# A change to a kernel

A Trainium2 kernel in raw Bass for eight cores. Each change is traced through the code before it is run; then its result is given, and at the end why.

## The inputs

From the reference program:

~~~python
D_MODEL = 1024
BATCH = 2
SEQ = 8192
DEPTH = 1
POOL_WIDTH = D_MODEL // 2
POOL_WINDOWS = (2, 4, 8, 16)
N_POOL_GROUPS = len(POOL_WINDOWS)
POOL_GROUP = POOL_WIDTH // N_POOL_GROUPS
ATTN_WIDTH = D_MODEL // 2
N_HEADS = 4
HEAD_DIM = ATTN_WIDTH // (2 * N_HEADS)
V_DIM = 2 * HEAD_DIM
Q_BLOCK = 128
N_BRANCHES = 2
D_FF = 4 * D_MODEL
IN_WIDTH = POOL_WIDTH + 2 * ATTN_WIDTH + N_HEADS * V_DIM + N_BRANCHES * D_MODEL
EPS = 1e-6
def setup_inputs(seed: int = 0) -> dict:
    key = jax.random.key(seed)
    ks = jax.random.split(key, 20)
    f32 = jnp.float32
    nrm = lambda k, shape, s: (jax.random.normal(k, shape, f32) * s).astype(f32)
    return {
        "x": nrm(ks[0], (BATCH, SEQ, D_MODEL), 1.0),
        "norm1_g": 1.0 + nrm(ks[1], (DEPTH, D_MODEL), 0.05),
        "w_in": nrm(ks[2], (DEPTH, D_MODEL, IN_WIDTH), D_MODEL ** -0.5),
        "gate_b": nrm(ks[3], (DEPTH, N_BRANCHES * D_MODEL), 0.02),
        "pool_w": nrm(ks[4], (DEPTH, N_POOL_GROUPS, POOL_GROUP, POOL_GROUP), POOL_GROUP ** -0.5),
        "pool_scale": 1.0 + nrm(ks[5], (DEPTH, POOL_WIDTH), 0.05),
        "q_norm_g": 1.0 + nrm(ks[6], (DEPTH, HEAD_DIM), 0.05),
        "k_norm_g": 1.0 + nrm(ks[7], (DEPTH, HEAD_DIM), 0.05),
        "lambda_q1": nrm(ks[8], (DEPTH, HEAD_DIM), 0.1),
        "lambda_k1": nrm(ks[9], (DEPTH, HEAD_DIM), 0.1),
        "lambda_q2": nrm(ks[10], (DEPTH, HEAD_DIM), 0.1),
        "lambda_k2": nrm(ks[11], (DEPTH, HEAD_DIM), 0.1),
        "subln_g": 1.0 + nrm(ks[12], (DEPTH, V_DIM), 0.05),
        "w_branch_a": nrm(ks[13], (DEPTH, POOL_WIDTH, D_MODEL), POOL_WIDTH ** -0.5),
        "w_branch_b": nrm(ks[14], (DEPTH, N_HEADS * V_DIM, D_MODEL), (N_HEADS * V_DIM) ** -0.5),
        "w_out": nrm(ks[15], (DEPTH, D_MODEL, D_MODEL), D_MODEL ** -0.5),
        "norm2_g": 1.0 + nrm(ks[16], (DEPTH, D_MODEL), 0.05),
        "w_ff1": nrm(ks[17], (DEPTH, D_MODEL, D_FF), D_MODEL ** -0.5),
        "w_ff2": nrm(ks[18], (DEPTH, D_FF, D_MODEL), D_FF ** -0.5),
    }
~~~

## The kernel

This version passes the check below. Parts that the changes do not touch are left out, as marked.

~~~python
import math
from contextlib import ExitStack
import numpy as np
import concourse.bass as bass
import concourse.mybir as mybir
from concourse.bass_utils import run_bass_kernel_spmd
from concourse.alu_op_type import AluOpType as ALU
F32 = mybir.dt.float32
BF16 = mybir.dt.bfloat16
U8 = mybir.dt.uint8
AF = mybir.ActivationFunctionType
D = 1024
# ... lines 13 to 15 left out
EPS = 1e-6
# ... lines 17 to 20 left out
NG = 16
# ... lines 22 to 35 left out
    def toks(self, off, n, count, name=""):
        first = self.tok(off, n, name)
        more = [Tok(name) for _ in range(count - 1)]
        for t in more:
            t.r = dict(first.r)
            self.regs.append((off, off + n, t))
        return [first] + more
    def tok(self, off, n, name=""):
        new = Tok(name)
        keep = []
        for lo, hi, o in self.regs:
            if lo < off + n and off < hi:
                o.dead = True
                for ins in ([o.w] if o.w is not None else []) + list(o.r.values()):
                    cur = new.r.get(ins.stream)
                    if cur is None or cur.idx < ins.idx:
                        new.r[ins.stream] = ins
                if not (off <= lo and hi <= off + n):
                    keep.append((lo, hi, o))
            else:
                keep.append((lo, hi, o))
        keep.append((off, off + n, new))
        self.regs = keep
        return new
class Ins:
    __slots__ = ("eng", "fn", "waits", "stream", "idx", "signal")
    def __init__(self, eng, fn, stream):
        self.eng = eng
        self.fn = fn
        self.waits = []
        self.stream = stream
        self.idx = None
        self.signal = False
class Prog:
# ... lines 70 to 78 left out
    def emit(self, eng, fn, reads=(), writes=(), stream=None):
# ... lines 80 to 82 left out
        st = self.streams.setdefault(sname, [])
        ins.idx = len(st)
# ... lines 85 to 108 left out
        for sn, d in need.items():
            d.signal = True
            wd[sn] = d.idx
            ins.waits.append(d)
# ... lines 113 to 120 left out
    def finalize(self, nc, sems, final_waits):
        val = {}
        for sname, st in self.streams.items():
# ... lines 124 to 133 left out
        def run(eng):
# ... lines 135 to 141 left out
            for d in final_waits.get(eng, ()):
                e.wait_ge(sems[d.stream], val[id(d)])
        return run
def I(name, *a, **k):
    return lambda e: getattr(e, name)(*a, **k)
# ... lines 147 to 149 left out
    def get(self, n):
        n = (n + 63) // 64 * 64
        for r in self.ranges:
            if r[1] - r[0] >= n:
                o = r[0]
                r[0] += n
                return o
        raise RuntimeError(f"arena OOM for {n}: {self.ranges}")
SCRATCH = 8192
ARENA_BYTES = 212736 + 16384 - SCRATCH
GB = 8256
VS = 130
def build_nc():
    nc = bass.Bass("TRN2", target_bir_lowering=False, dynamic_dma_scratch_size=SCRATCH)
    def din(name, shape):
        return nc.dram_tensor(name, shape, F32, kind="ExternalInput").ap()
# ... lines 166 to 184 left out
    x1s = nc.dram_tensor("x1s", [2048, D], F32, kind="Internal").ap()
    def dbf(name, shape):
        return nc.dram_tensor(name, shape, BF16, kind="Internal").ap()
# ... lines 188 to 193 left out
    hsp = dbf("hsp", [NG * 128, 1024])
    P = Prog()
    M = Mem()
    es = ExitStack()
    with es:
        arena = es.enter_context(nc.sbuf_tensor("arena", [128, ARENA_BYTES], U8))
# ... lines 200 to 206 stand in the diff
        def view(off, shape, dt):
            esz = 4 if dt == F32 else 2
            n = 1
            for d_ in shape:
                n *= d_
            v = arena[:, off:off + n * esz].bitcast(dt)
            if len(shape) == 2:
                return v.rearrange("p (a b) -> p a b", b=shape[1])
            if len(shape) == 1:
                return v
            return v.rearrange("p (a b c) -> p a b c", b=shape[1], c=shape[2])
        def bank(i):
            return psum[:, 512 * i:512 * (i + 1)]
        tb = [Tok(f"bank{i}") for i in range(8)]
# ... lines 221 to 230 left out
        Q0 = A0.get(16384)
        T0 = A0.get(0)
# ... lines 233 to 235 left out
        small = view(o_small, [128], F32)
        biasv = view(o_bias, [NDIST * 16], F32)
        R = [KV0 + 4 * GB * i for i in range(4)]
        t_const = Tok("const"); t_small = Tok("small"); t_bias = Tok("bias"); t_tri = Tok("tri")
        t_g1c = Tok("g1c"); t_lamc = Tok("lamc")
        o_cst = KV0 + 9 * GB
        cstv = view(o_cst, [384], F32)
        t_cst = M.tok(o_cst, 1536, "cst")
        t_warm = Tok("warm")
        P.emit("dve", I("memset", small[:, 92:93], 1.0), writes=[t_warm])
# ... lines 246 to 251 stand in the diff
        KTg = [view(KV0 + g * GB, [4, 512], BF16) for g in range(NG)]
        Vg = [view(KV0 + g * GB + 4096, [4, 4 * VS], BF16) for g in range(NG)]
        QT = [view(Q0 + 4096 * s, [4, 512], BF16) for s in range(4)]
# ... lines 255 to 257 left out
        o_wm = [T0, T0 + 8192, T0 + 16384]
        o_hT = [T0 + 24576, T0 + 32768]
        o_xs = [T0 + 40960 + 4096 * i for i in range(3)]
        o_hb = [T0 + 53248, T0 + 55296]
        o_sq = [T0 + 57344, T0 + 58368, T0 + 68608]
# ... lines 263 to 269 stand in the diff
        t_hT = [M.toks(o, 8192, 4, "hT") for o in o_hT]
        sqs = [view(o, [512], BF16) for o in o_sq]; t_sq = [M.tok(o, 1024, "sq") for o in o_sq]
# ... lines 272 to 274 left out
        t_sc = [Tok(f"sc{i}") for i in range(8)]
# ... lines 276 to 311 left out
        def norm_pieces(srcs):
            NA, NB_ = [], []
# ... lines 314 to 346 left out
        t_hsp = [Tok(f"hsp{g}") for g in range(NG)]
# ... lines 348 to 350 left out
        def proj_pieces(g):
# ... lines 352 to 377 left out
            def v_piece(r):
                def piece():
                    flush_pend(1 if r == 0 else 0)
                    if r == 2:
                        P.emit("sync", I("dma_start", out=hsp[g * 128:(g + 1) * 128, :].rearrange("p (k t) -> p k t", t=128),
                                         in_=hT[:, :, 0:128]), reads=[th[0]], writes=[t_hsp[g]], stream="shs")
                    bi = 5 + r % 2
# ... lines 385 to 391 stand in the diff
                return piece
            def k_piece(h):
                def piece():
                    bi = kqb()
# ... lines 396 to 402 stand in the diff
            def q_piece():
                bi = kqb()
                for h in range(4):
# ... lines 406 to 412 stand in the diff
                def piece():
                    fn()
# ... lines 415 to 426 left out
        t_stg = [[M.tok(o + 8192 * hk, 8192, "stg") for hk in range(2)] for o in stg_off]
        stgv = [view(o, [8, 512], F32) for o in stg_off]
        def load_wm(i, hk):
            P.emit("sync", I("dma_start", out=stgv[i][:, hk * 4:hk * 4 + 4, :],
                             in_=w_qkv[i * 128:(i + 1) * 128, hk * 2048:(hk + 1) * 2048].rearrange("p (k c) -> p k c", c=512)),
                   writes=[t_stg[i][hk]], stream=f"lws{i}{hk}")
        def conv_wm(i, w_, hk, eng, ks=range(4)):
            for kc in [4 * hk + k for k in ks]:
# ... lines 435 to 454 stand in the diff
        lamv = view(o_lam, [256], F32)
        t_lam = M.tok(o_lam, 1024, "lam")
        o_subg = T0 + 69632
        subgv = view(o_subg, [128], F32)
        t_subg = M.tok(o_subg, 512, "subg")
# ... lines 460 to 495 left out
        def both(*fns):
            def f():
                for fn in fns:
                    fn()
            return f
# ... lines 501 to 515 left out
        for g in range(NG):
# ... lines 517 to 519 left out
            if g == 0:
                L1 = pa_ld[-4:]
                A[0] = both(NA[2], A[0], L1[0], L1[1])
                A[1] = both(NA[3], A[1], NB_[2], lambda: conv_wm(1, wk, 0, "act"), lambda: load_wm(2, 0), L1[2])
                A[2] = both(A[2], NB_[3], lambda: conv_wm(1, wk, 1, "dve", (0, 1)), lambda: conv_wm(1, wk, 1, "act", (2, 3)))
                A[5] = both(A[5], L1[3], lambda: load_wm(2, 1))
# ... lines 526 to 533 stand in the diff
                NA, NB_ = N1, B1
                if g == 2 or g == 3:
                    NA = NA + [NH[g - 2]]; NB_ = NB_ + [NHB[g - 2]]
# ... lines 537 to 548 left out
        o_hT3 = T0 + 16384
# ... lines 550 to 553 left out
        NPT = 3
        o_pl = [T0 + 55424, T0 + 56448]
        o_PT = [T0 + 49280 + 2048 * i for i in range(NPT)]
        o_Oev = T0 + 57472
# ... lines 558 to 564 stand in the diff
        on = view(o_on, [4, 128], BF16)
        Oev = view(o_Oev, [4, 2, 129], F32)
# ... lines 567 to 570 left out
        t_t = M.tok(o_t, 2048, "t"); t_o = M.tok(o_o, 2048, "o"); t_on = M.tok(o_on, 1024, "on")
        t_Oev = M.tok(o_Oev, 4160, "Oev")
        t_rz = Tok("rz"); t_ssq = Tok("ssq"); t_rs = Tok("rs")
# ... lines 574 to 598 left out
        T = {}
        def lazy(name, off, n):
# ... lines 601 to 607 stand in the diff
        uT = view(o_uT, [4, 144], F32)
        sb_ = [view(o, [4, 144], F32) for o in o_s]
        pooled_ = [view(o, [512], BF16) for o in o_pl]
        dq = []
        wp = view(o_wp, [4, 128], BF16); gbv = view(o_gb, [16], F32); corrv = view(o_corr, [4, 16], F32)
        ring = [view(o, [4096], BF16) for o in o_ring]
        merged = view(o_merged, [8, 512], BF16)
        xr = [view(o, [512], F32) for o in o_xr]
        t_x1d = [[Tok("x1d") for _ in range(4)] for _ in range(4)]
        wu3 = view(o_gt[0], [8, 512], BF16)
        def load_small():
            T["wp"] = M.tok(o_wp, 1024, "wp")
            P.emit("sync", I("dma_start", out=view(o_wp, [512], BF16), in_=wpb), reads=[t_pcp], writes=[T["wp"]], stream="lsm")
# ... lines 621 to 642 stand in the diff
                       reads=[t_wch[n], t_pcab], writes=[t], stream=f"rg{k}")
            elif kind == "wo":
# ... lines 645 to 665 stand in the diff
        def G(mms, fin, gap=1, pre=None):
            return dict(mms=mms, fin=fin, gap=gap, pre=pre)
        def grp_halo(g):
            st = {}
            def mk(kc):
                def f():
                    if kc == 0:
                        st["b"] = pick()
                    P.emit("pe", I("matmul", bank(st["b"])[:, 0:256], lhsT=wu3[:, kc, g * 128:(g + 1) * 128], rhs=hTh[:, kc, :],
                                   start=(kc == 0), stop=(kc == 7)), reads=[T["wu"], t_hTh], writes=[tb[st["b"]]])
                return f
# ... lines 677 to 680 left out
        def grp_u(s, g, wuv, wtok, after=None):
            st = {}
            def mk(kc):
                def f():
# ... lines 685 to 692 stand in the diff
                t_uT = lazy("uT", o_uT, 2304)
                t_s = [lazy(f"s{i}", o_s[i], 2304) for i in range(2)]
# ... lines 695 to 717 left out
                def pooled():
# ... lines 719 to 721 left out
                    P.emit("dve", I("scalar_tensor_tensor", out=pooled_[g % 2].rearrange("p (b t) -> p b t", t=128), in0=cur[:, :, 16:144],
                                    scalar=1.0 / POOL_W[g], in1=uT[:, :, 16:144], op0=ALU.mult, op1=ALU.subtract),
                           reads=[tcur, t_uT], writes=[t_pl])
# ... lines 725 to 735 stand in the diff
                flush_dq()
# ... lines 737 to 739 left out
            def fin():
                t = lazy("mixed", o_mixed, 4096)
                if inattn[0]:
                    P.emit("dve", I("tensor_scalar", out=mixed[:, g, :], in0=bank(st["b"]), scalar1=small[:, 24 + g:25 + g], scalar2=None,
                                    op0=ALU.mult), reads=[tb[st["b"]], t_small], writes=[t])
# ... lines 745 to 752 stand in the diff
            def mk(kc):
# ... lines 754 to 765 stand in the diff
                P.emit("act", I("activation", out=gts[gi], in_=bank(st["b"]), func=AF.Tanh, scale=0.5,
                                bias=gbv[:, br * 8 + fo:br * 8 + fo + 1]),
# ... lines 768 to 773 left out
        def grp_br(s, fo, br):
            st = {}
            gi = (fo % 2) * 2 + br
            def mk(j):
                def f():
# ... lines 779 to 785 stand in the diff
                    else:
                        rhs, tr = onT[:, s % 2, j * 512:(j + 1) * 512], t_onS[s % 2]
                    P.emit("pe", I("matmul", bank(st["b"]), lhsT=ring[k][:, c0:c0 + 128], rhs=rhs, start=(j == 0), stop=(j == 3)),
                           reads=[T[f"ring{k}"], tr], writes=[tb[st["b"]]])
                return f
            def fin():
                P.emit("dve", I("scalar_tensor_tensor", out=gts[gi], in0=gts[gi], scalar=1.0, in1=bank(st["b"]), op0=ALU.add, op1=ALU.mult),
                       reads=[tb[st["b"]]], writes=[T[f"gt{gi}"]])
                if br == 1:
                    yb_done[s] += 1
# ... lines 796 to 826 stand in the diff
                return f
            def fin():
# ... lines 829 to 842 stand in the diff
            return G([mk(kc) for kc in range(8)], fin)
        def F3(s, after_gates=None):
            out = []
            for fo in range(9):
                if fo < 8:
                    out += [grp_gate(s, fo, 0), grp_gate(s, fo, 1, after_gates if fo == 7 else None)]
                if fo > 0:
                    out += [grp_br(s, fo - 1, 0), grp_br(s, fo - 1, 1)]
            return out
        def F4(s):
# ... lines 853 to 880 stand in the diff
                if cur_g[0] is None:
                    if prio:
                        prio.pop(0)()
                        ready[0] = pe_ns[0] + 850
# ... lines 885 to 892 stand in the diff
                    if cur_g[0]["pre"]:
                        cur_g[0]["pre"]()
                        ready[0] = pe_ns[0] + 850
                        return
                g = cur_g[0]
                g["mms"][cur_g[1]]()
                cur_g[1] += 1
                pe_ns[0] += 216
                budget -= 1
                if cur_g[1] == len(g["mms"]):
                    cur_g[0] = None
                    g["fin"]()
                    ready[0] = pe_ns[0] + (850 if g["gap"] == 1 else 1700)
                    return
        order = [(s, h) for s in (3, 2, 1, 0) for h in range(4)]
        tiles = []
        for idx, (s, h) in enumerate(order):
# ... lines 910 to 926 left out
        NT = len(tiles)
        ptc = [0]
        sc_ = [0]
        def emit_qk(tl):
# ... lines 931 to 942 left out
            c0 = 256 * i0
            bc = bcol(d, r, h)
            rd = [tb[2 * sp + 1]] + ([tb[2 * sp]] if i0 < 2 else [])
            tl["mark"] = Tok("mark")
# ... lines 947 to 957 stand in the diff
            last = tl.get("last", False)
            for i in range(i0, 4):
                g = 4 * s + i - d
                for c in range(2):
                    a = i * 2 + c
                    ob = bank(4 + a // 3)[:, 129 * (a % 3):129 * (a % 3) + 129]
                    P.emit("pe", I("matmul", ob, lhsT=PT[pt][:, a * 128:(a + 1) * 128], rhs=Vg[g][:, r, h * VS:h * VS + 129],
# ... lines 965 to 1010 stand in the diff
            heads_done[s] += 1
            onstate[0] = None
            bi = pick()
            b7 = bank(bi).bitcast(BF16)
            for i in range(4):
                P.emit("pe", I("transpose", out=b7[:, i * 128:(i + 1) * 128], in_=on[:, i, :], identity=ident),
                       reads=[t_on, t_const], writes=[tb[bi]])
            P.emit("dve", I("tensor_copy", out=onT[:, s % 2, h * 512:(h + 1) * 512], in_=b7[:, 0:512]),
                   reads=[tb[bi]], writes=[t_onS[s % 2]])
# ... lines 1020 to 1024 left out
        def load_w(which, q, j):
            tl_, o_, src, tok, sn = ((t_w1, o_w1, w1_b, t_pc1, 0), (t_w2, o_w2, w2_b, t_pc2, 4))[which]
            if tl_[q] is None:
                tl_[q] = M.tok(o_[q], 16384, f"w{which}{q}")
            P.emit("sync", I("dma_start", out=view(o_[q] + j * 4096, [2048], BF16), in_=src[q * 128:(q + 1) * 128, j * 2048:(j + 1) * 2048]),
                   reads=[tok], writes=[tl_[q]], stream=f"lf{sn + q}")
        LAG = 2
        hooks = {}
        def at(i, fn):
            hooks.setdefault(i, []).append(fn)
        starts = [i for i, t_ in enumerate(tiles) if t_.get("first")]
        ends = [i for i, t_ in enumerate(tiles) if t_.get("last")]
        for idx, (s, h) in enumerate(order):
            e = ends[idx]
# ... lines 1039 to 1048 stand in the diff
                at(22 + 12 * n + q, lambda n=n, q=q: fold_mul(n, q))
        assert not early
# ... lines 1051 to 1053 left out
        def prep3():
            load_small()
# ... lines 1056 to 1078 stand in the diff
                for g in first_yb:
                    g["nb"] = ends[eidx] + 18
# ... lines 1081 to 1085 left out
        for q in range(4):
            base = ends[7] if q < 2 else ends[11]
            for j in range(4):
# ... lines 1089 to 1095 stand in the diff
        o_ost = [T0 + 32768, T0 + 63488]
        xn = [view(o, [1024], F32) for o in o_xn]
        hb3 = [view(o, [1024], BF16) for o in o_hb3]
        g2bv = view(o_g2, [1024], F32)
        rl = [view(o, [512], F32) for o in o_rl]
        ost = [view(o, [1024], F32) for o in o_ost]
        o_aT = Q0
# ... lines 1103 to 1108 stand in the diff
        def load_g2():
            T["g2"] = M.tok(o_g2, 4096, "g2")
            P.emit("sync", I("dma_start", out=g2bv, in_=g2b), writes=[T["g2"]], stream="ld_g2")
        def p3b_norm(n, s):
            d = n % 2
            LD, NA, NB_ = [], [], []
            for blk in range(4):
# ... lines 1116 to 1123 left out
                def pa(blk=blk, st=st, ld=ld):
# ... lines 1125 to 1128 left out
                    tx = T[f"xn{kx}"]; th = lazy(f"hb3{k}", o_hb3[k], 2048)
                    g2v, g2k = (g2t, "g2t") if n == 0 else (g2bv, "g2")
                    ss = small[:, 8 + c:9 + c]
                    P.emit("act", I("activation", out=hb3[k], in_=xn[kx], func=AF.Square, accum_out=ss),
                           reads=[tx], writes=[th, t_sc[c]])
# ... lines 1134 to 1141 stand in the diff
                    norm_B(hb3[k], T[f"hb3{k}"], h2Ts[d][:, :, blk * 128:(blk + 1) * 128], [t_h], nb())
                LD.append(ld)
                NA.append(pa)
                NB_.append(pb)
            return LD, NA, NB_
# ... lines 1147 to 1153 stand in the diff
        BUD = {3: 1, 2: 2, 1: 3, 0: 4}
        for i in range(NT):
# ... lines 1156 to 1167 stand in the diff
            if g is None:
                if prio:
# ... lines 1170 to 1174 left out
                    g["pre"]()
            for k in range(cur_g[1], len(g["mms"])):
# ... lines 1177 to 1202 stand in the diff
        finals = {}
        def p3b_comp(n, s):
# ... lines 1205 to 1246 left out
        for n, s in enumerate((3, 2, 1, 0)):
            A = p3b_comp(n, s)
            if n + 1 < 4:
# ... lines 1250 to 1256 stand in the diff
            else:
                for a in A:
# ... lines 1259 to 1305 left out
    blk = np.kron(np.eye(2, dtype=np.float32), np.ones((64, 64), np.float32))
# ... lines 1307 to 1357 left out
~~~

## The check

Each version is built for the chip and then run in the instruction-level simulator with its race detector on. The run must end, and the outputs must be finite and agree with the reference within bounds. A version can fail by a data race, a semaphore race, a deadlock, NaN or inf, wrong values, a read of memory that it has not written, or a refusal by the build. The simulator fills memory that was never written with NaN and refuses most reads of bytes that still belong to an earlier tile.

## Change 1, to the kernel above

~~~diff
--- before.py
+++ after.py
@@ -200,7 +200,7 @@
         psum = es.enter_context(nc.psum_tensor("psum", [128, 4096], F32))
         stream_names = list(ENGS) + ["ld_c0", "ld_c1", "ld_cp", "ldx0", "ldx1", "ldx2", "lws00", "lws01", "lws10", "lws11", "lws20", "lws21", "shs",
                                      "pcab", "pco", "pcp", "pc1", "pc2", "fst0", "fst1", "fwr0", "fwr1", "lxr2", "lxr3", "lsm", "lwu", "lht", "rg0", "rg1", "rg2",
-                                     "lxr0", "lxr1", "ldn0", "ldn1", "ldn2", "ldn3", "sx0", "sx1", "sx2", "sx3", "ldo0", "ldo1",
+                                     "lxr0", "lxr1", "lxr4", "lxr5", "lht0", "ldn0", "ldn1", "ldn2", "ldn3", "sx0", "sx1", "sx2", "sx3", "sx4", "sx5", "ldo0", "ldo1",
                                      "so0", "so1", "ld_g2", "ld_g1", "ld_sg"] + [f"lf{i}" for i in range(8)]
         sems = {n: es.enter_context(nc.semaphore(n)) for n in stream_names}
         block = es.enter_context(nc.Block())
@@ -246,6 +246,7 @@
         P.emit("act", I("activation", out=small[:, 93:94], in_=small[:, 92:93], func=AF.Ln), reads=[t_warm], writes=[t_warm])
         def first_consts():
             P.emit("sync", I("dma_start", out=cstv, in_=cst), writes=[t_cst], stream="ld_cp")
+            LD[1]()
             P.emit("sync", I("dma_start", out=small[:, 24:38], in_=smalls), writes=[t_small, t_g1c], stream="ld_c0")
             for i, o_, t_ in ((0, o_ident, t_const), (2, o_blk, t_const), (1, o_tri, t_tri)):
                 P.emit("dve", I("tensor_copy", out=view(o_, [128], BF16), in_=cstv[:, 128 * i:128 * (i + 1)]), reads=[t_cst], writes=[t_])
@@ -263,7 +264,7 @@
         o_lnr = [T0 + 59392, T0 + 61440]
         o_hTh = T0 + 63488
         wv, wk, wq = [view(o, [8, 512], BF16) for o in o_wm]
-        t_wm = [M.tok(o, 8192, "wm") for o in o_wm]
+        t_wm = [M.toks(o, 8192, 8, "wm") for o in o_wm]
         xs = [view(o, [1024], F32) for o in o_xs]; t_xs = [M.tok(o, 4096, "xs") for o in o_xs]
         hbs = [view(o, [1024], BF16) for o in o_hb]; t_hb = [M.tok(o, 2048, "hb") for o in o_hb]
         hTs = [view(o, [8, 512], BF16) for o in o_hT]
@@ -385,7 +386,7 @@
                     for kc in range(8):
                         P.emit("pe", I("matmul", bank(bi), lhsT=hT[:, kc, r * 128:(r + 1) * 128], rhs=wv[:, kc, :],
                                        start=(kc == 0), stop=(kc == 7)),
-                               reads=[t_wm[0], th[r]], writes=[tb[bi]])
+                               reads=[t_wm[0][kc], th[r]], writes=[tb[bi]])
                     P.emit("dve", I("tensor_copy", out=Vg[g][:, r, :].rearrange("p (h e) -> p h e", e=VS)[:, :, 0:128],
                                     in_=bank(bi).rearrange("p (h e) -> p h e", e=128)),
                            reads=[tb[bi]], writes=[t_V[g]])
@@ -396,7 +397,7 @@
                     for kc in range(8):
                         P.emit("pe", I("matmul", bank(bi), lhsT=wk[:, kc, h * 128:(h + 1) * 128], rhs=hT[:, kc, :],
                                        start=(kc == 0), stop=(kc == 7)),
-                               reads=[t_wm[1]] + th, writes=[tb[bi]])
+                               reads=[t_wm[1][kc]] + th, writes=[tb[bi]])
                     flush_pend(1)
                     norm_tail(bi, 37, KTg[g][:, h, :], t_KT[g], bank)
                 return piece
@@ -406,7 +407,7 @@
                     for kc in range(8):
                         P.emit("pe", I("matmul", bank(bi)[:, h * 128:(h + 1) * 128], lhsT=wq[:, kc, h * 128:(h + 1) * 128],
                                        rhs=hT[:, kc, 0:128], start=(kc == 0), stop=(kc == 7)),
-                               reads=[t_wm[2], th[0]], writes=[tb[bi]])
+                               reads=[t_wm[2][kc], th[0]], writes=[tb[bi]])
                 flush_pend(1)
                 norm_tail(bi, 36, QT[g // 4][:, :, (g % 4) * 128:(g % 4 + 1) * 128], t_Q[g // 4], None)
             def cast_piece(fn, last):
@@ -435,20 +436,21 @@
                 sc = small[:, 28 + kc:29 + kc]
                 if eng == "act":
                     P.emit("act", I("activation", out=w_[:, kc, :], in_=stgv[i][:, kc, :], func=AF.Copy, scale=sc),
-                           reads=[t_stg[i][hk], t_g1c], writes=[t_wm[i]])
+                           reads=[t_stg[i][hk], t_g1c], writes=[t_wm[i][kc]])
                 else:
                     P.emit(eng, I("tensor_scalar", out=w_[:, kc, :], in0=stgv[i][:, kc, :], scalar1=sc, scalar2=None, op0=ALU.mult),
-                           reads=[t_stg[i][hk], t_g1c], writes=[t_wm[i]])
+                           reads=[t_stg[i][hk], t_g1c], writes=[t_wm[i][kc]])
         NA, NB_ = norm_pieces(group_srcs(0))
         LD = pa_ld[:4]
         A_first = proj_pieces(0)
         LD[0]()
         first_consts()
-        load_wm(0, 0); LD[1](); load_wm(0, 1); LD[2]()
+        load_wm(0, 0); load_wm(0, 1); LD[2]()
         NA[0](); NB_[0]()
         LD[3](); load_wm(1, 0); load_wm(1, 1)
-        conv_wm(0, wv, 0, "dve")
         NA[1](); NB_[1]()
+        conv_wm(0, wv, 0, "dve", (0, 1))
+        conv_wm(0, wv, 0, "act", (2, 3))
         conv_wm(0, wv, 1, "dve", (0, 1))
         conv_wm(0, wv, 1, "act", (2, 3))
         o_lam = T0 + 67584
@@ -526,8 +528,9 @@
                 first_q = A.pop()
                 A.append(late_consts)
             if g == 1:
-                A[2] = both(A[2], lambda: conv_wm(2, wq, 0, "dve"))
-                A[3] = both(A[3], lambda: conv_wm(2, wq, 1, "dve"), first_q)
+                A[0] = both(A[0], lambda: conv_wm(2, wq, 0, "act"))
+                A[1] = both(A[1], lambda: conv_wm(2, wq, 1, "act"))
+                A[3] = both(A[3], first_q)
             if g == 2:
                 A[0] = both(A[0], lam_calc)
             if g + 1 < NG:
@@ -558,7 +561,7 @@
         o_on = T0 + 62144
         o_ring = [R[3] + 8192 * i for i in range(3)]
         o_merged = R[3] + 24576
-        o_xr = [Q0 + 12288, Q0 + 14336, T0 + 63488, T0 + 65536]
+        o_xr = [Q0 + 12288, Q0 + 14336, T0 + 63488, T0 + 65536, Q0 + 8192, Q0 + 10240]
         onT = view(o_onT, [2, 4 * 512], BF16)
         tmp = view(o_t, [4, 128], F32)
         oo = view(o_o, [4, 128], F32)
@@ -601,7 +604,8 @@
             if name not in T:
                 T[name] = M.tok(off, n, name)
             return T[name]
-        hT3 = view(o_hT3, [8, 512], BF16)
+        o_hTs = {3: o_hT3, 2: o_hT3, 1: o_hT3, 0: R[0] + 24576}
+        hT3 = {k: view(o, [4, 8, 128], BF16) for k, o in o_hTs.items()}
         uh = view(o_uh, [4, 256], F32)
         gts = [view(o, [512], F32) for o in o_gt]
         mixed = view(o_mixed, [4, 512], BF16)
@@ -621,22 +625,24 @@
             for nm, off, n, v_, src in (("gb", o_gb, 64, gbv, gate_b), ("corr", o_corr, 256, view(o_corr, [64], F32), corr)):
                 T[nm] = M.tok(off, n, nm)
                 P.emit("sync", I("dma_start", out=v_, in_=src), writes=[T[nm]], stream="lsm")
+        def half_gb():
             P.emit("dve", I("tensor_scalar", out=gbv, in0=gbv, scalar1=0.5, scalar2=None, op0=ALU.mult),
                    reads=[T["gb"]], writes=[T["gb"]])
         def load_wu3():
             T["wu"] = M.tok(o_gt[0], 8192, "wu3")
             P.emit("sync", I("dma_start", out=view(o_gt[0], [4096], BF16), in_=wub), reads=[t_wub], writes=[T["wu"]], stream="lwu")
+        def hkey(s):
+            return "hT0" if s == 0 else "hT3"
         def load_hT(s):
-            th = lazy("hT3", o_hT3, 8192)
+            assert s > 0 or not inattn[0]
+            th = lazy(hkey(s), o_hTs[s], 8192)
             for b in range(4):
                 g = 4 * s + b
-                P.emit("sync", I("dma_start", out=hT3[:, :, b * 128:(b + 1) * 128],
-                                 in_=hsp[g * 128:(g + 1) * 128, :].rearrange("p (k t) -> p k t", t=128)),
-                       reads=[t_hsp[g]], writes=[th], stream="lht")
-        ringc = [0]
-        def ring_load(kind, n=0):
-            k = ringc[0] % 3
-            ringc[0] += 1
+                P.emit("sync", I("dma_start", out=view(o_hTs[s] + 2048 * b, [1024], BF16), in_=hsp[g * 128:(g + 1) * 128, :]),
+                       reads=[t_hsp[g]], writes=[th], stream="lht0" if s == 0 else "lht")
+        slot_of = {}
+        def ring_load(k, kind, n, s):
+            slot_of[(kind, n, s)] = k
             t = lazy(f"ring{k}", o_ring[k], 8192)
             if kind == "fo":
                 P.emit("sync", I("dma_start", out=ring[k][:, 0:3072], in_=wch[n * 128:(n + 1) * 128, :]),
@@ -645,21 +651,13 @@
                 P.emit("sync", I("dma_start", out=ring[k], in_=wob[n * 128:(n + 1) * 128, :]), reads=[t_pco], writes=[t], stream=f"rg{k}")
             else:
                 P.emit("sync", I("dma_start", out=ring[k], in_=wub), reads=[t_wub], writes=[t], stream=f"rg{k}")
-            return k
         seq = []
         for s in (3, 2, 1, 0):
-            seq += [("fo", n) for n in range(8)]
-            seq += [("wo", 0), ("wu", 0), ("wo", 1)] if s > 0 else [("wo", 0), ("wo", 1)]
-        seqi = [0]
-        def ring_next():
-            if seqi[0] < len(seq):
-                ring_load(*seq[seqi[0]])
-                seqi[0] += 1
-        use = [0]
-        def ring_use():
-            k = use[0] % 3
-            use[0] += 1
-            return k
+            seq += [("fo", n, s) for n in range(8)]
+            seq += [("wu", 0, s), ("wo", 0, s), ("wo", 1, s)] if s > 0 else [("wo", 0, s), ("wo", 1, s)]
+        def ring_next(k):
+            if seq:
+                ring_load(k, *seq.pop(0))
         inattn = [True]
         def pick():
             return 7 if inattn[0] else nb()
@@ -685,8 +683,8 @@
                     if kc == 0:
                         st["b"] = pick()
                     w_ = wuv()
-                    P.emit("pe", I("matmul", bank(st["b"]), lhsT=w_[:, kc, g * 128:(g + 1) * 128], rhs=hT3[:, kc, :],
-                                   start=(kc == 0), stop=(kc == 7)), reads=[wtok(), T["hT3"]], writes=[tb[st["b"]]])
+                    P.emit("pe", I("matmul", bank(st["b"]), lhsT=w_[:, kc, g * 128:(g + 1) * 128], rhs=hT3[s][:, :, kc, :],
+                                   start=(kc == 0), stop=(kc == 7)), reads=[wtok(), T[hkey(s)]], writes=[tb[st["b"]]])
                 return f
             def fin():
                 flush_dq()
@@ -725,11 +723,15 @@
                 dq.append(pooled)
                 if after:
                     after()
-            return G([mk(kc) for kc in range(8)], fin)
+            g_ = G([mk(kc) for kc in range(8)], fin)
+            g_["chain"] = True
+            return g_
         def flush_dq(n=99):
             while dq and n > 0:
                 dq.pop(0)()
                 n -= 1
+                if not dq:
+                    dq_t[0] = tile_no[0]
         def grp_pm(g):
             st = {}
             def f():
@@ -745,8 +747,9 @@
                 else:
                     P.emit("act", I("activation", out=mixed[:, g, :], in_=bank(st["b"]), func=AF.Copy, scale=small[:, 24 + g:25 + g]),
                            reads=[tb[st["b"]], t_small], writes=[t])
-            return G([f], fin)
-        rfo = {}
+            g_ = G([f], fin)
+            g_["chain"] = True
+            return g_
         def grp_gate(s, fo, br, after=None):
             st = {}
             gi = (fo % 2) * 2 + br
@@ -754,12 +757,10 @@
                 def f():
                     if kc == 0:
                         st["b"] = pick()
-                        if br == 0:
-                            rfo[(s, fo)] = ring_use()
-                    k = rfo[(s, fo)]
+                    k = slot_of[("fo", fo, s)]
                     c0 = kc * 256 + br * 128
-                    P.emit("pe", I("matmul", bank(st["b"]), lhsT=ring[k][:, c0:c0 + 128], rhs=hT3[:, kc, :],
-                                   start=(kc == 0), stop=(kc == 7)), reads=[T[f"ring{k}"], T["hT3"]], writes=[tb[st["b"]]])
+                    P.emit("pe", I("matmul", bank(st["b"]), lhsT=ring[k][:, c0:c0 + 128], rhs=hT3[s][:, :, kc, :],
+                                   start=(kc == 0), stop=(kc == 7)), reads=[T[f"ring{k}"], T[hkey(s)]], writes=[tb[st["b"]]])
                 return f
             def fin():
                 t = lazy(f"gt{gi}", o_gt[gi], 2048)
@@ -779,7 +780,7 @@
                     if j == 0:
                         st["b"] = pick()
                         assert br == 0 or heads_done[s] == 4
-                    k = rfo[(s, fo)]
+                    k = slot_of[("fo", fo, s)]
                     c0 = 2048 + br * 512 + j * 128
                     if br == 0:
                         rhs, tr = mixed[:, j, :], T["mixed"]
@@ -796,31 +797,30 @@
                     t = lazy("merged", o_merged, 8192)
                     P.emit("dve", I("tensor_tensor", out=merged[:, fo, :], in0=gts[gi - 1], in1=gts[gi], op=ALU.add),
                            reads=[T[f"gt{gi - 1}"], T[f"gt{gi}"]], writes=[t])
-                    ring_next()
+                    ring_next(slot_of[("fo", fo, s)])
             g_ = G([mk(j) for j in range(4)], fin)
             g_["yb"] = br == 1
             return g_
         xrc = [0]
         outq = [(s, hf, blk) for s in (3, 2, 1, 0) for hf in range(2) for blk in range(4)]
+        def xk(n):
+            return n % 4 if n < 8 else (n - 8) % 6
         def load_xr(n):
             if n >= len(outq):
                 return
             s, hf, blk = outq[n]
-            k = n % 4
+            k = xk(n)
             t = lazy(f"xr{k}", o_xr[k], 2048)
             g = 4 * s + blk
             P.emit("sync", I("dma_start", out=xr[k], in_=xkv[g * 512:g * 512 + 128, hf * 512:(hf + 1) * 512]),
                    writes=[t], stream=f"lxr{k}")
-        rwo = {}
         def grp_out(s, hf, blk, after=None):
             st = {}
             def mk(kc):
                 def f():
                     if kc == 0:
                         st["b"] = pick()
-                        if blk == 0 and (s, hf) not in rwo:
-                            rwo[(s, hf)] = ring_use()
-                    k = rwo[(s, hf)]
+                    k = slot_of[("wo", hf, s)]
                     P.emit("pe", I("matmul", bank(st["b"]), lhsT=merged[:, kc, blk * 128:(blk + 1) * 128],
                                    rhs=ring[k][:, kc * 512:(kc + 1) * 512], start=(kc == 0), stop=(kc == 7)),
                            reads=[T[f"ring{k}"], T["merged"]], writes=[tb[st["b"]]])
@@ -829,14 +829,14 @@
                 n = xrc[0]
                 xrc[0] += 1
                 assert outq[n] == (s, hf, blk)
-                k = n % 4
+                k = xk(n)
                 P.emit("dve", I("scalar_tensor_tensor", out=xr[k], in0=bank(st["b"]), scalar=0.5, in1=xr[k], op0=ALU.mult, op1=ALU.add),
                        reads=[tb[st["b"]]], writes=[T[f"xr{k}"]])
                 r0 = s * 512 + blk * 128
-                P.emit("sync", I("dma_start", out=x1s[r0:r0 + 128, hf * 512:(hf + 1) * 512], in_=xr[k]),
-                       reads=[T[f"xr{k}"]], writes=[t_x1d[s][blk]], stream=f"sx{s}")
+                P.emit("pool", I("dma_start", out=x1s[r0:r0 + 128, hf * 512:(hf + 1) * 512], in_=xr[k]),
+                       reads=[T[f"xr{k}"]], writes=[t_x1d[s][blk]], stream=f"sx{k}")
                 if blk == 3:
-                    ring_next()
+                    ring_next(slot_of[("wo", hf, s)])
                 load_xr(n + 4)
                 if after:
                     after()
@@ -853,28 +853,22 @@
             o = {(hf, b): grp_out(s, hf, b) for hf in range(2) for b in range(4)}
             if s == 0:
                 return [o[(hf, b)] for hf in range(2) for b in range(4)]
-            cur = {}
             def wuv():
-                return ring[cur["k"]].rearrange("p (k c) -> p k c", c=512)
+                return ring[slot_of[("wu", 0, s)]].rearrange("p (k c) -> p k c", c=512)
             def wtok():
-                return T[f"ring{cur['k']}"]
-            us = [grp_u(s - 1, g, wuv, wtok, ring_next if g == 3 else None) for g in range(4)]
-            u0 = us[0]["mms"][0]
-            def first_u():
-                cur["k"] = ring_use()
-                u0()
-            us[0]["mms"][0] = first_u
+                return T[f"ring{slot_of[('wu', 0, s)]}"]
+            us = [grp_u(s - 1, g, wuv, wtok, (lambda: ring_next(slot_of[("wu", 0, s)])) if g == 3 else None) for g in range(4)]
             oo_ = [o[(hf, b)] for hf in range(2) for b in range(4)]
             p_ = [grp_pm(g) for g in range(4)]
-            return [oo_[0], us[0], oo_[1], oo_[2], us[1], p_[0], oo_[3], oo_[4], us[2], p_[1], oo_[5], oo_[6], us[3], p_[2], oo_[7], p_[3]]
+            return [us[0], oo_[0], oo_[1], us[1], p_[0], oo_[2], oo_[3], us[2], p_[1], oo_[4], oo_[5], us[3], p_[2], oo_[6], oo_[7], p_[3]]
         fq = []
         prio = []
+        dq_t = [0]
         cur_g = [None, 0]
         pe_ns = [0.0]
         ready = [0.0]
         tile_no = [0]
         def pump(budget):
-            flush_dq(1)
             if pe_ns[0] < ready[0]:
                 return
             while budget > 0:
@@ -885,8 +879,7 @@
                         return
                     if not fq or fq[0].get("nb", 0) > tile_no[0]:
                         return
-                    if fq[0].get("rest", 0) > 0:
-                        fq[0]["rest"] -= 1
+                    if fq[0].get("chain") and (dq or tile_no[0] < dq_t[0] + 2):
                         return
                     cur_g[0] = fq.pop(0)
                     cur_g[1] = 0
@@ -947,11 +940,13 @@
             P.emit("act", I("activation", out=PT[pt][:, c0:1024], in_=psum[:, 1024 * sp + c0:1024 * (sp + 1)],
                             func=AF.Exp, scale=SCALE, bias=biasv[:, bc:bc + 1]),
                    reads=rd + [t_bias], writes=[t_PT[pt], tl["mark"]])
-            if d == 0 and r == 0:
+            tl["pt"] = pt
+        def emit_tri(tl):
+            if tl["d"] == 0 and tl["r"] == 0:
+                pt = tl["pt"]
                 pv = PT[pt].rearrange("p (a t) -> p a t", t=128)
                 P.emit("dve", I("tensor_tensor", out=pv, in0=pv, in1=tri.unsqueeze(1).broadcast_to([128, 8, 128]), op=ALU.mult),
                        reads=[t_PT[pt], t_tri], writes=[t_PT[pt]])
-            tl["pt"] = pt
         def emit_pv(tl):
             s, h, d, r, i0 = tl["s"], tl["h"], tl["d"], tl["r"], tl["i0"]
             pt = tl["pt"]
@@ -965,46 +960,58 @@
                                    start=(a in tl["st"]), stop=last, skip_group_check=True),
                            reads=[t_V[g], t_PT[pt]], writes=[tb[4 + a // 3]])
         def fin1(idx):
+            assert not fnq
             for b_, lo, n in ((4, 0, 387), (5, 387, 387), (6, 774, 258)):
                 P.emit("dve", I("tensor_copy", out=Oflat[:, lo:lo + n], in_=bank(b_)[:, 0:n]),
                        reads=[tb[b_]], writes=[t_Oev])
-        def fin1b(idx):
+        def head_end(idx, s, h):
             k = idx % 2
             rz = small[:, 56 + 8 * k:64 + 8 * k].rearrange("p (i c) -> p i c", c=2)
-            P.emit("dve", I("reciprocal", out=rz, in_=Oev[:, :, :, 128]), reads=[t_Oev], writes=[t_rz])
-            P.emit("dve", I("tensor_scalar", out=rz[:, :, 1], in0=rz[:, :, 1], scalar1=small[:, 3:4], scalar2=None, op0=ALU.mult),
-                   reads=[t_rz, t_lamc], writes=[t_rz])
-            for i in range(4):
-                P.emit("dve", I("tensor_scalar", out=tmp[:, i, :], in0=Oev[:, i, 0, 0:128], scalar1=rz[:, i, 0:1],
-                                scalar2=None, op0=ALU.mult), reads=[t_Oev, t_rz], writes=[t_t])
-        def fin1c(idx):
-            k = idx % 2
-            rz = small[:, 56 + 8 * k:64 + 8 * k].rearrange("p (i c) -> p i c", c=2)
-            for i in range(4):
-                P.emit("dve", I("scalar_tensor_tensor", out=oo[:, i, :], in0=Oev[:, i, 1, 0:128], scalar=rz[:, i, 1:2],
-                                in1=tmp[:, i, :], op0=ALU.mult, op1=ALU.add), reads=[t_Oev, t_rz, t_t], writes=[t_o])
-        def fin1d(idx):
-            for i in range(4):
-                P.emit("dve", I("scalar_tensor_tensor", out=tmp[:, 0, :], in0=oo[:, i, :], scalar=1.0, in1=oo[:, i, :],
+            rs = small[:, 80:84]
+            def wide(v):
+                return v.unsqueeze(2).broadcast_to([128, 4, 128])
+            def q1():
+                P.emit("dve", I("reciprocal", out=rz, in_=Oev[:, :, :, 128]), reads=[t_Oev], writes=[t_rz])
+                P.emit("dve", I("tensor_scalar", out=rz[:, :, 1], in0=rz[:, :, 1], scalar1=small[:, 3:4], scalar2=None, op0=ALU.mult),
+                       reads=[t_rz, t_lamc], writes=[t_rz])
+            def q2():
+                P.emit("dve", I("tensor_tensor", out=tmp, in0=Oev[:, :, 0, 0:128], in1=wide(rz[:, :, 0]), op=ALU.mult),
+                       reads=[t_Oev, t_rz], writes=[t_t])
+            def q3():
+                P.emit("dve", I("tensor_tensor", out=oo, in0=Oev[:, :, 1, 0:128], in1=wide(rz[:, :, 1]), op=ALU.mult),
+                       reads=[t_Oev, t_rz], writes=[t_o])
+            def q4():
+                P.emit("dve", I("tensor_tensor", out=oo, in0=tmp, in1=oo, op=ALU.add), reads=[t_t], writes=[t_o])
+            def q5(i):
+                P.emit("dve", I("scalar_tensor_tensor", out=tmp[:, i, :], in0=oo[:, i, :], scalar=1.0, in1=oo[:, i, :],
                                 op0=ALU.mult, op1=ALU.mult, accum_out=small[:, 72 + i:73 + i]),
                        reads=[t_o], writes=[t_t, t_ssq])
-        def fin1e(idx):
-            rs = small[:, 80:84]
-            if idx < 3:
-                P.emit("act", I("activation", out=rs, in_=small[:, 72:76], func=AF.Ln, scale=1.0 / 128, bias=EPS),
-                       reads=[t_ssq], writes=[t_rs])
-                P.emit("act", I("activation", out=rs, in_=rs, func=AF.Exp, scale=-0.5), reads=[t_rs], writes=[t_rs])
-            else:
+            def q7():
                 P.emit("dve", I("tensor_scalar", out=rs, in0=small[:, 72:76], scalar1=1.0 / 128, scalar2=EPS, op0=ALU.mult, op1=ALU.add),
                        reads=[t_ssq], writes=[t_rs])
                 P.emit("pool", I("tensor_tensor", out=rs, in0=rs, in1=mhalf, op=ALU.pow), reads=[t_rs, t_small], writes=[t_rs])
+            def q9():
+                assert onstate[0] is None
+                onstate[0] = idx
+                P.emit("dve", I("tensor_tensor", out=oo, in0=oo, in1=wide(rs), op=ALU.mult), reads=[t_rs], writes=[t_o])
+            def q10():
+                P.emit("dve", I("tensor_tensor", out=on, in0=oo, in1=subgv.unsqueeze(1).broadcast_to([128, 4, 128]), op=ALU.mult),
+                       reads=[t_o, t_subg], writes=[t_on])
+            def nop():
+                pass
+            return [q1, q2, q3, q4, lambda: (q5(0), q5(1)), lambda: (q5(2), q5(3)), q7, nop, nop, q9, q10,
+                    lambda: prio.append(lambda: fin3(idx, s, h))]
+        fnq = []
+        turn = [0]
+        def lazy_step():
+            turn[0] += 1
+            if dq and (turn[0] % 2 or not fnq):
+                flush_dq(1)
+                if tile_no[0] < ends[11]:
+                    return
+            if fnq:
+                fnq.pop(0)()
         onstate = [None]
-        def fin2(idx):
-            assert onstate[0] is None
-            onstate[0] = idx
-            for i in range(4):
-                P.emit("dve", I("scalar_tensor_tensor", out=on[:, i, :], in0=oo[:, i, :], scalar=small[:, 80 + i:81 + i], in1=subgv,
-                                op0=ALU.mult, op1=ALU.mult), reads=[t_o, t_rs, t_subg], writes=[t_on])
         def fin3(idx, s, h):
             assert onstate[0] == idx
             assert s > 1 or yb_done[s + 2] == 8
@@ -1039,10 +1046,7 @@
             at(e, lambda idx=idx: fin1(idx))
             if idx + 1 < len(order):
                 at(starts[idx] + 3, lambda idx=idx: make_qz(idx + 1, *order[idx + 1]))
-                offs = (1, 4, 7, 11, 14, 16) if idx < 11 else (1, 3, 5, 8, 10, 12)
-                for off, fn in zip(offs, (fin1b, fin1c, fin1d, fin1e, fin2)):
-                    at(e + off, lambda idx=idx, fn=fn: fn(idx))
-                at(e + offs[5], lambda idx=idx, s=s, h=h: prio.append(lambda: fin3(idx, s, h)))
+            at(e, lambda idx=idx, s=s, h=h: fnq.extend(head_end(idx, s, h)))
         for n in range(10):
             at(2 + 12 * n, lambda n=n: fold_load(n))
             for q in range(4):
@@ -1056,23 +1060,23 @@
             load_wu3()
             load_hT(3)
         at(136, prep3)
+        at(200, half_gb)
         def phase3():
             fq.extend([grp_halo(g) for g in range(4)])
             u = [grp_u(3, g, lambda: wu3, lambda: T["wu"]) for g in range(4)]
             pm = [grp_pm(g) for g in range(4)]
-            pm[3]["rest"] = 8
             fq.extend([u[0], u[1], pm[0], u[2], pm[1], u[3], pm[2], pm[3]])
         at(146, phase3)
         def start_ring():
-            for _ in range(3):
-                ring_next()
+            for k in range(3):
+                ring_next(k)
             for n in range(4):
                 load_xr(n)
         at(ends[3], start_ring)
         def all_work():
             last_pm = None
             for s, eidx in ((3, 3), (2, 7), (1, 11), (0, 15)):
-                f3 = F3(s, (lambda s=s: load_hT(s - 1)) if s > 0 else None)
+                f3 = F3(s, (lambda s=s: load_hT(s - 1)) if s > 1 else None)
                 if last_pm:
                     f3 = f3[:4] + [last_pm] + f3[4:]
                 first_yb = [g for g in f3 if g.get("yb")]
@@ -1089,7 +1093,7 @@
                 at(base + 3 + ((q % 2) * 4 + j) * 5, lambda q=q, j=j: load_w(0, q, j))
         o_h2T = [T0 + 49280, T0 + 16384]
         h2Ts = [view(o, [8, 512], BF16) for o in o_h2T]
-        o_xn = [T0 + 45184, T0 + 24576, Q0 + 4096, Q0 + 8192]
+        o_xn = [T0 + 45184, T0 + 24576, Q0 + 4096, R[0] + 16384]
         o_hb3 = [T0 + 57472, T0 + 59520, T0 + 45184, T0 + 47232]
         o_g2 = T0 + 36864
         o_rl = [T0 + 28672, T0 + 30720]
@@ -1103,6 +1107,8 @@
         aT = view(o_aT, [32, 512], BF16)
         hbc = [0]
         g2t = view(Q0, [1024], F32)
+        def nop():
+            pass
         def load_g2t():
             T["g2t"] = M.tok(Q0, 4096, "g2t")
             P.emit("sync", I("dma_start", out=g2t, in_=g2b), writes=[T["g2t"]], stream="ld_g2")
@@ -1134,8 +1140,14 @@
                     P.emit("dve", I("tensor_scalar", out=ss, in0=ss, scalar1=1.0 / D, scalar2=EPS, op0=ALU.mult, op1=ALU.add),
                            reads=[t_sc[c]], writes=[t_sc[c]])
                     P.emit("pool", I("tensor_tensor", out=ss, in0=ss, in1=mhalf[:, 0:1], op=ALU.pow), reads=[t_sc[c], t_small], writes=[t_sc[c]])
-                    P.emit("dve", I("scalar_tensor_tensor", out=hb3[k], in0=xn[kx], scalar=ss, in1=g2v, op0=ALU.mult, op1=ALU.mult),
-                           reads=[tx, t_sc[c], T[g2k]], writes=[th])
+                    def scale():
+                        P.emit("dve", I("scalar_tensor_tensor", out=hb3[k], in0=xn[kx], scalar=ss, in1=g2v, op0=ALU.mult, op1=ALU.mult),
+                               reads=[tx, t_sc[c], T[g2k]], writes=[th])
+                    if n == 0:
+                        fnq.append(nop)
+                        fnq.append(scale)
+                    else:
+                        scale()
                 def pb(blk=blk, st=st):
                     k = st["x"]
                     t_h = lazy(f"h2T{d}", o_h2T[d], 8192)
@@ -1147,7 +1159,6 @@
         LD2, NA2, NB2 = p3b_norm(0, 3)
         at(starts[15] + 2, load_g2t)
         at(starts[13], LD2[0])
-        at(starts[13] + 1, LD2[1])
         qp = 0
         for _ in range(LAG):
             emit_qk(tiles[qp]); qp += 1
@@ -1156,12 +1167,15 @@
             if qp < NT:
                 emit_qk(tiles[qp]); qp += 1
             emit_pv(tiles[i])
+            if i + 1 < NT:
+                emit_tri(tiles[i + 1])
             for fn in hooks.get(i, ()):
                 fn()
             pe_ns[0] += 223 * (4 - tiles[i]["i0"])
             tile_no[0] = i
             if i < NT - 1:
-                pump(BUD[tiles[i]["s"]])
+                pump(BUD[tiles[i]["s"]] + (4 if tiles[i].get("last") else 0))
+                lazy_step()
         LASTIDX = len(order) - 1
         def drain_one():
             g = cur_g[0]
@@ -1177,26 +1191,31 @@
                 g["mms"][k]()
             cur_g[0] = None
             g["fin"]()
+            last_dve[0] = not (g.get("chain") or g["gap"] == 2)
+        last_dve = [False]
         if cur_g[0] is not None:
             drain_one()
         inattn[0] = False
         cnt = 0
-        sched = {1: [lambda: fin1b(LASTIDX)], 3: [lambda: fin1c(LASTIDX)], 5: [lambda: fin1d(LASTIDX)], 6: [lambda: fin1e(LASTIDX)],
-                 8: [lambda: fin2(LASTIDX)], 10: [lambda: prio.append(lambda: fin3(LASTIDX, 0, 3))], 12: [NA2[0], LD2[2]], 15: [NA2[1], LD2[3]]}
-        for i in range(8):
-            sched.setdefault(6 + 5 * i, []).append(lambda i=i: load_w(1, i // 4, i % 4))
-        ahead = {33: NB2[0], 31: NA2[2], 29: NB2[1], 27: NA2[3], 25: NB2[2], 21: NB2[3]}
+        load_hT(0)
+        sched = {1: [LD2[1]], 13: [NA2[0], lambda: fnq.append(LD2[2])], 17: [NA2[1], lambda: fnq.append(LD2[3])]}
+        for i in range(4):
+            sched.setdefault(6 + 5 * i, []).append(lambda i=i: load_w(1, 0, i))
+        ahead = {33: NB2[0], 32: NA2[2], 28: NB2[1], 27: NA2[3], 22: load_g2, 20: NB2[2], 8: NB2[3]}
         while fq or prio:
             drain_one()
-            flush_dq(2)
+            n_lazy = 1 if last_dve[0] else 2
+            for _ in range(n_lazy):
+                lazy_step()
             cnt += 1
             for fn in sched.pop(cnt, ()):
                 fn()
             fn = ahead.pop(len(fq), None)
             if fn and not prio:
+                if fn in (NB2[0], NB2[1], NB2[2], NB2[3]):
+                    assert not fnq
                 fn()
-        assert not sched and not ahead
-        load_g2()
+        assert not sched and not ahead and not fnq and not dq
         t_aT = [M.tok(o_aT + 1024 * i, 1024, "aT") for i in range(32)]
         t_rl = [M.tok(o, 2048, "rl") for o in o_rl]
         t_ost = [M.tok(o, 4096, "ost") for o in o_ost]
@@ -1250,7 +1269,7 @@
                 LD_, NA, NB_ = p3b_norm(n + 1, 3 - n - 1)
                 if n == 0:
                     LD_[0](); LD_[1]()
-                    for q in (2, 3):
+                    for q in (1, 2, 3):
                         for j in range(4):
                             load_w(1, q, j)
                 sched_AB(A, NA, NB_, [0, 1, 2, 3], [2, 3, 4, 5])
~~~

### Trace

1. Hunks in order.
- Streams `lxr4`, `lxr5`, `lht0`, `sx4`, `sx5` are added. `first_consts` issues `LD[1]()`.
- `t_wm` becomes eight tokens per matrix, and the V, K, Q matmuls and `conv_wm` index them by `kc`. The convert order changes, and the wq converts move to ACT in pieces 0 and 1 of g=1.
- `o_xr` gains Q0+8192 and Q0+10240. `hT3` becomes a dict of [4,8,128] views, with s=0 at R[0]+24576. The `gb` halving moves to tile 200.
- Ring slots become explicit through `slot_of`. The `wu` load and `us[0]` come first.
- x1s stores move to Pool on `sx{k}`. A `chain` gate replaces `rest`.
- The triangle mask moves to `emit_tri`. The head end becomes a queue `fnq` of twelve pieces with broadcast operands.
- `xn[3]` moves to R[0]+16384, and the w2 load q=1 is delayed. The tail schedule and `load_g2` move.

2. Weight tokens. `toks(o, 8192, 8)` returns eight tokens, each carrying the reads of the range, all registered in `regs`. `conv_wm` writes `t_wm[i][kc]`, and the matmul on `wv[:, kc, :]` reads `t_wm[0][kc]`. Converts of matrix 0 cover kc 0,1 (DVE), 2,3 (ACT), 4,5 (DVE), 6,7 (ACT), all eight. For wq, `load_wm(2, 0)` and `load_wm(2, 1)` are emitted in g=0. The g=1 converts follow, and `first_q` is still in piece 3, after both. Closed.

3. hT layout. Each `hsp` block row is `(k t)`, 1024 bf16. It is copied flat to `o_hTs[s] + 2048 * b`, which is [8,128] for block b. `hT3[s][:, :, kc, :]` is then [128,4,128], 512 columns in block order, matching the 512-column bank. The hT0 range ends at 24576+8192 = 32768, below 4·GB = 33024. Closed.

4. Is T["hT0"] present when `grp_u(0, ...)` runs? `load_hT(0)` comes after `inattn[0] = False`, while `us[0]` now heads F4(1). The tiling lines are left out; with distances up to 4s+3 and r of four, s=0 would have 64 tiles. F3(1)'s first branch-b group waits for ends[11]+18, leaving about 46 pumps. After it come 12 gates of 8 matmuls (two pumps each at budget 4) and about 15 branch groups. Each group also costs a gap of at least 850 ns, against tiles of 223 to 892 ns. Gaps alone take at least 23 µs of roughly 26 µs, before the second pumps of gates and the rounding up. F3(1) cannot finish inside the attention, so `us[0]` comes later. Closed under that tile count.

5. Ring. The start loads fo0, fo1, fo2 into slots 0, 1, 2. The branch fin of fo0 reloads slot 0 with fo3, before its gates. Fins of fo5, fo6, fo7 load wu, wo0, wo1. In F4, `oo_[3]` frees wo0's slot and loads the next fo0. `us[3]` then loads fo1 and `oo_[7]` loads fo2, all before the next F3. For s=0, fo5 and fo6 load wo0 and wo1, and `seq` is empty after. Each `slot_of` key precedes its use. Closed.

6. xr. Numbers 0 to 7 use k=n%4 and 8 to 13 use k=0..5; n=14 uses k=0. Fin 8 loads n=12 into xr4 and fin 10 loads n=14 into xr0, whose store was n=8. xr4 lies on QT[2]; s=2 attention has ended by n=8. `lazy` through `M.tok` inherits the readers of that range. Closed.

7. x1s stores. Can a reader of `t_x1d[s][blk]` miss the first half? Stores n=8 (sx0) and n=12 (sx4) write the same token from different streams, so the later inherits the earlier writer as a need. For n=0 and n=4, the load into xr0 lies between and waits for store 0. That load also keeps two transfers off one `sx0` count. The Trainium skill's DMA page requires the full increment before data counts as landed; each wait is on the last value. DMAs on the Pool queue are legal, SBUF to DRAM without cast. Closed.

8. Head end. `wide(rz[:, :, 0])` is [128,4,128], matching `Oev[:, :, 0, 0:128]`; the dtypes are fp32, and `on` is bf16 as before. `q4` reads `oo` just written by `q3` but lists only `reads=[t_t], writes=[t_o]`. The Trainium skill's VectorE page says queue order does not make a same-engine read-after-write safe. A wait on `t_o`'s writer must come from the write list, and the emit lines deciding this are left out. Open, with some risk. In `q9`, Pool's result in `rs` is awaited, and Pool awaited `q7`, so `oo` is settled.

9. `assert not fnq`. A head of s=0 would give 16 `lazy_step` calls from e to e+15. After ends[11] each call pops one piece even with `dq` pending, and twelve pieces fit. Earlier heads are longer; alternate turns suffice. `fin3` reaches `prio` about step 12, and the next `q9` comes more than 12 tiles later. Closed.

10. Mask. `emit_tri(tiles[i + 1])` runs after `emit_pv(tiles[i])`, so before the next PV. `tl["pt"]` exists because LAG is 2. What about tile 0? The loop starts with tiles[1], and no printed line masks tiles[0]. If tile 0 has d=0 and r=0, its mask is lost and head 0 of s=3 is wrong. Tile order is in left-out lines. Per-tile start sets `a in tl["st"]` and `stop=last` fit an order in which the full-width d=0 tiles come late, but do not prove it. Open.

11. Tail. At count 13 `NA2[0]` claims hb3[2], which overlaps Qz[0]. The last twelve pieces have had at least twelve steps by then. `NB2[1]` at 28 follows `NA2[2]` at 32, so nop and scale are gone. `h2T` at T0+49280 is claimed at length 33, after the last pm (36 left). w2 q=1 covers xn[3] and hT0 only after the tail, and `M.tok` carries their readers. `load_g2` at 22 claims T0+36864..40960 while F3(0) still runs. The owner of those bytes is in left-out lines. Open.

12. Weighing. Slots, streams, ring and hT0 close. Three points stay open on unseen lines. First in weight is the unmasked tile 0, which would give wrong values; then `q4`'s missing read token, a race; then the earlier g2 load. None is shown to fail by printed lines. The riskiest new access that does close is the read of hT0 in `us[0]`, closed by `load_hT(0)` before the tail loop and the pacing of step 4. A pass is the more likely outcome, with wrong values as the main alternative.

Verdict before the run: it passes the check (chance of passing: 62 in 100).

### Result

The version passed the check. It also gave the right result on a Trainium2 chip.

## Why change 1 passed

A near version failed with a semaphore race:

~~~text
SemaphoreRace: Pool (I-4496) increments semaphore 147:sx3 from 16 to 32 and is not ordered after SP (I-431)'s wait for it >= 16, which can be met by Pool (I-4494) (incremented it to 16) and also by this update: on hardware the wait may pass after either.
~~~

From that version to this one:

~~~diff
--- before.py
+++ after.py
@@ -201,5 +201,5 @@
         stream_names = list(ENGS) + ["ld_c0", "ld_c1", "ld_cp", "ldx0", "ldx1", "ldx2", "lws00", "lws01", "lws10", "lws11", "lws20", "lws21", "shs",
                                      "pcab", "pco", "pcp", "pc1", "pc2", "fst0", "fst1", "fwr0", "fwr1", "lxr2", "lxr3", "lsm", "lwu", "lht", "rg0", "rg1", "rg2",
-                                     "lxr0", "lxr1", "lxr4", "lxr5", "lht0", "ldn0", "ldn1", "ldn2", "ldn3", "sx0", "sx1", "sx2", "sx3", "ldo0", "ldo1",
+                                     "lxr0", "lxr1", "lxr4", "lxr5", "lht0", "ldn0", "ldn1", "ldn2", "ldn3", "sx0", "sx1", "sx2", "sx3", "sx4", "sx5", "ldo0", "ldo1",
                                      "so0", "so1", "ld_g2", "ld_g1", "ld_sg"] + [f"lf{i}" for i in range(8)]
         sems = {n: es.enter_context(nc.semaphore(n)) for n in stream_names}
@@ -835,5 +835,5 @@
                 r0 = s * 512 + blk * 128
                 P.emit("pool", I("dma_start", out=x1s[r0:r0 + 128, hf * 512:(hf + 1) * 512], in_=xr[k]),
-                       reads=[T[f"xr{k}"]], writes=[t_x1d[s][blk]], stream=f"sx{s}")
+                       reads=[T[f"xr{k}"]], writes=[t_x1d[s][blk]], stream=f"sx{k}")
                 if blk == 3:
                     ring_next(slot_of[("wo", hf, s)])
@@ -1008,5 +1008,5 @@
             if dq and (turn[0] % 2 or not fnq):
                 flush_dq(1)
-                if tile_no[0] < 560:
+                if tile_no[0] < ends[11]:
                     return
             if fnq:
@@ -1199,5 +1199,5 @@
         cnt = 0
         load_hT(0)
-        sched = {1: [LD2[1]], 13: [NA2[0], LD2[2]], 17: [NA2[1], LD2[3]]}
+        sched = {1: [LD2[1]], 13: [NA2[0], lambda: fnq.append(LD2[2])], 17: [NA2[1], lambda: fnq.append(LD2[3])]}
         for i in range(4):
             sched.setdefault(6 + 5 * i, []).append(lambda i=i: load_w(1, 0, i))
~~~

The easiest place to break was the count that orders reuse of an `xr` buffer. Before this change both the x1s store and the load of `load_xr(n + 4)` were issued from sync, so the wait for store n stood ahead of store n+1 in one queue, and a shared `sx{s}` was harmless. The change moves the store to Pool.

With `stream=f"sx{s}"`, stores 0 and 1 of s=3 both raise `sx3`, and nothing holds store 1's increment behind SP's wait for store 0 or behind store 0's own increment. The message shows this: Pool I-4494 makes 16, Pool I-4496 makes 32, and SP I-431's wait for at least 16 can be met after either. I-431 is likely `load_xr(4)`, which refills `xr[0]`; the message does not name the buffer.

The deciding line is `stream=f"sx{k}"`, with `sx4` and `sx5` added for the six slots. The next store on slot k needs the multiply-add into `xr[k]`, that needs the load, and the load waited for the previous store of slot k. So no second increment of one semaphore can come before that wait. The rule is the message's, and it agrees with the Trainium skill's DMA page, which asks for one semaphore per in-flight slot.

The trace in hindsight. The forecast was right. Step 7 decided it: the load into xr0 "keeps two transfers off one `sx0` count", which is the ordering that the near version lacked, though step 12 named the hT0 read as the riskiest access instead. Steps 8, 10 and 11 rested on left-out lines, and step 4 on an assumed tile count. The pass settles them for this program: tile 0 needs no mask, `q4` is ordered after `q3`, hT0 is loaded before `us[0]`, and the earlier `load_g2` meets no race. Step 11's statement that w2 q=1 covers xn[3] and hT0 also rests on offsets that are left out.

To carry over. When stores move to another engine's queue, check whether a wait that used to sit between two increments of one semaphore still orders them, or whether something else orders the second after the first; if several stores can be in flight and a wait counts only some of them, give each buffer slot its own semaphore.
